# A change to a kernel

A Trainium2 kernel in Tile. Each change is traced through the code before it is run; then its result is given, and at the end why.

## The inputs

From the reference program:

~~~python
D_MODEL = 1024
BATCH = 1
SEQ = 256
DEPTH = 1
CHUNK = 64
D_SSM = D_MODEL // 2
SSM_GROUP = 16
N_GROUPS = D_SSM // SSM_GROUP
STATE = 64
N_HEADS = 8
HEAD_DIM = 64
D_ATTN = N_HEADS * HEAD_DIM
D_IN = D_SSM + 3 * D_ATTN
D_FF = 4 * D_MODEL
Q_BLOCK = 128
EPS = 1e-6
DT_MIN = 1e-3
DT_MAX = 1e-1
DEPTH_2 = 2
CONF_WIDTH = 512
CONF_KERNEL = 31
SC_WIDTH = 512
SC_KERNEL = 3
MLA_HEADS = 8
QK_NOPE = 64
QK_ROPE = 32
V_HEAD = 64
Q_LORA = 384
KV_LORA = 256
MLA_WIDTH = MLA_HEADS * V_HEAD
ROPE_THETA = 10000.0
N_BRANCH = 3
LN_EPS = 1e-5
RMS_EPS = 1e-6
DEEPNORM_ALPHA = (2 * DEPTH_2) ** 0.25
DEEPNORM_BETA = (8 * DEPTH_2) ** -0.25
ADA_SCALE = 0.5
IN_SIZES = (2 * CONF_WIDTH, CONF_WIDTH, 3 * SC_WIDTH, SC_WIDTH, Q_LORA, KV_LORA, QK_ROPE, MLA_WIDTH, N_BRANCH * D_MODEL)
D_IN_2 = 2 * CONF_WIDTH + CONF_WIDTH + 3 * SC_WIDTH + SC_WIDTH + Q_LORA + KV_LORA + QK_ROPE + MLA_WIDTH + N_BRANCH * D_MODEL
_drawn_inputs = setup_inputs
def setup_inputs(seed=0):
    out = dict(first_inputs(seed))
    for name, value in second_inputs(seed + 1).items():
        if name != "x":
            out[name + "_2"] = value
    return out
def setup_inputs(seed=0):
    import zlib
    import numpy as np
    out = dict(_drawn_inputs(seed))
    spreads = {}
    factors = {'norm_mix': 5.242,
     'A_re': 200.0,
     'A_im': 3.214,
     'log_dt': 3.423,
     'B_re': 4.565,
     'B_im': 4.572,
     'C_re': 4.59,
     'C_im': 4.588,
     'b_glu': 8.0,
     'b_gate': 8.0,
     'norm_mlp': 3.313,
     'norm_final': 2.754,
     'b_ada_2': 8.0,
     'conv_a_w_2': 3.494,
     'conv_a_b_2': 8.0,
     'ln_a_g_2': 8.0,
     'ln_a_b_2': 8.0,
     'w_a_out_2': 3.21,
     'q_norm_g_2': 8.0,
     'kv_norm_g_2': 8.0,
     'w_uq_2': 8.0,
     'w_ukv_2': 4.176,
     'w_c_out_2': 4.274}
    for name, (base, spread) in spreads.items():
        noise = np.random.default_rng([zlib.crc32(name.encode()), seed]).standard_normal(out[name].shape)
        drawn = base * np.exp(spread * noise) if base else spread * noise
        out[name] = __import__('jax').numpy.asarray(drawn.astype(out[name].dtype))
    for name, factor in factors.items():
        out[name] = (out[name] * factor).astype(out[name].dtype)
    return out
~~~

## The kernel

This version passes the check below. Parts that the changes do not touch are left out, as marked.

~~~python
import math
from contextlib import ExitStack
import numpy as np
import concourse.bass as bass
import concourse.tile as tile
from concourse import mybir
F32 = mybir.dt.float32
F32R = mybir.dt.float32r
I32 = mybir.dt.int32
AF = mybir.ActivationFunctionType
ALU = mybir.AluOpType
PSUM = bass.MemoryType.PSUM
ADD, SUB, MUL, MAX, MIN = ALU.add, ALU.subtract, ALU.mult, ALU.max, ALU.min
P = 128
T = 256
D = 1024
KT = 8
MAGIC = 1.5 * 2.0**23
# ... lines 19 to 22 left out
TWO_PI = 2.0 * math.pi
NLAYER = 2
def _cols(v):
    return np.ascontiguousarray(v.reshape(-1, P).T)
def _wblk(w, c0, c1, k0=0, k1=None):
    k1 = w.shape[0] if k1 is None else k1
    b = w[k0:k1, c0:c1].reshape((k1 - k0) // P, P, c1 - c0)
    return b.transpose(1, 0, 2).reshape(P, -1)
class Pack:
    def __init__(self):
        self.parts, self.at, self.n = [], {}, 0
    def add(self, name, a):
        a = np.asarray(a)
        a = a.reshape(P, -1)
        self.at[name] = (self.n, a.shape[1])
        self.n += a.shape[1]
        self.parts.append(a)
    def array(self):
        return np.ascontiguousarray(np.concatenate(self.parts, axis=1))
def layout(inp):
    g = {k: np.asarray(v) for k, v in inp.items()}
    arrays = {}
    x = g["x"][0]
    arrays["xT"] = np.ascontiguousarray(x.T.reshape(KT, P, T).transpose(1, 0, 2))
    def ssm(a):
        return a.reshape(16, 2 * 64).T
    p1 = Pack()
    p1.add("A_re", ssm(g["A_re"][0]))
    p1.add("A_im", ssm(g["A_im"][0]))
    p1.add("log_dt", ssm(np.broadcast_to(g["log_dt"][0][:, None], (32, 64))))
    p1.add("norm_mix", _cols(g["norm_mix"][0]))
    p1.add("iota", np.broadcast_to(np.arange(64, dtype=np.float32), (P, 64)))
    p1.add("c", _cols(g["c_2"][0]))
    p2, pb = Pack(), Pack()
    for n in ("B_re", "B_im"):
# ... lines 58 to 65 stand in the diff
    s = np.arange(T)[None, :]
    m05 = np.concatenate([(s[:, :P] < q), (s < q + P)], axis=1).astype(np.float32) * np.float32(0.5)
    pb.add("m05", m05)
    big = np.where(s - P <= q, 0.0, BIG).astype(np.float32)
    p2.add("big", big)
    d1 = np.zeros((P, 386), np.float32)
    d1[:, 128] = 1.0
    d1[:, 385] = 1.0
    pb.add("d1", d1)
    perm = np.zeros((P, P), np.float32)
    for m in range(P):
        i = m % 32
        if i < 16:
            perm[m + 16, m] = -1.0
        else:
            perm[m - 16, m] = 1.0
    p2.add("perm", perm)
    inv = (10000.0 ** (-np.arange(0, 32, 2, dtype=np.float64) / 32)).astype(np.float32)
    p2.add("inv", np.tile(inv, 8).reshape(P, 1))
    pb.add("b_gate", _cols(g["b_gate"][0]))
    pb.add("b_glu", _cols(g["b_glu"][0]))
    p2.add("norm_mlp", _cols(g["norm_mlp"][0]))
    p2.add("norm_final", _cols(g["norm_final"]))
    p3 = Pack()
    for l in range(NLAYER):
        p3.add(f"b_ada{l}", _cols(g["b_ada_2"][l]))
        p3.add(f"caw{l}", g["conv_a_w_2"][l].reshape(31, 4, P).transpose(2, 1, 0))
        p3.add(f"cab{l}", _cols(g["conv_a_b_2"][l]))
        p3.add(f"lag{l}", _cols(g["ln_a_g_2"][l]))
        p3.add(f"lab{l}", _cols(g["ln_a_b_2"][l]))
        p3.add(f"cbw{l}", g["conv_b_w_2"][l].reshape(3, 4, P).transpose(2, 1, 0))
        p3.add(f"qng{l}", _cols(g["q_norm_g_2"][l]))
        p3.add(f"kvg{l}", _cols(g["kv_norm_g_2"][l]))
        p3.add(f"lng{l}", _cols(g["ln_g_2"][l]))
        p3.add(f"lnb{l}", _cols(g["ln_b_2"][l]))
    packs = {"p1": p1, "pb": pb, "p2": p2, "p3": p3}
    for k, p in packs.items():
        arrays[k] = p.array()
    arrays["pos"] = np.ascontiguousarray(g["positions_2"])
    chunks = []
    def put(kind, kt, cols, a):
        assert a.shape == (P, kt * cols), (kind, a.shape, kt, cols)
        chunks.append((kind, kt, cols, a))
# ... lines 109 to 124 left out
    for l in range(NLAYER):
        wa = g["w_ada_2"][l]
        ada.append([("ada%d" % l, 1, 1024, _wblk(wa, 1024 * r, 1024 * r + 1024, P * k, P * k + P))
                    for r in range(3) for k in range(KT)])
    for i in range(32):
        put("ff1", 8, 128, _wblk(g["w_ff1"][0], 128 * i, 128 * i + 128))
        if i < 24:
            chunks.append(ada[0][i])
# ... lines 133 to 136 left out
    for l in range(NLAYER):
# ... lines 138 to 140 left out
        lat = np.concatenate([w[:, 3584:4224]] + [w[:, 4224:4256]] * 4, axis=1)
        colblk("lat", lat, 0, 768)
        colblk("cg", w, 4256, 4768)
        wq = g["w_uq_2"][l].reshape(384, 8, 96)
        wq = np.concatenate([wq[:, :, :64].reshape(384, 512), wq[:, :, 64:].reshape(384, 256)], axis=1)
        colblk("uq", wq, 0, 768, 256)
        wkv = g["w_ukv_2"][l].reshape(256, 8, 128)
        wkv = np.concatenate([wkv[:, :, :64].reshape(256, 512), wkv[:, :, 64:].reshape(256, 512)], axis=1)
        colblk("ukv", wkv, 0, 1024, 512)
        colblk("xb", w, 1536, 2048)
        colblk("gc", w, 2560, 3072)
        colblk("gb", w, 2048, 2560)
        colblk("bg", w, 3072, 3584)
        colblk("ag", w, 1024, 1536)
        for i in range(24):
            put("ml", 8, 128, _wblk(w, 4768 + 128 * i, 4896 + 128 * i))
            if l + 1 < NLAYER:
                chunks.append(ada[l + 1][i])
        for i in range(4):
            for n in ("w_a_out_2", "w_b_out_2", "w_c_out_2"):
                put("out", 4, 256, _wblk(g[n][l], 256 * i, 256 * i + 256))
        colblk("wo", g["w_o_2"][l], 0, 1024)
    meta, off, flat = [], 0, []
    for kind, kt, cols, a in chunks:
        meta.append((kind, kt, cols, off))
        flat.append(np.ascontiguousarray(a).reshape(-1))
        off += kt * cols * P
# ... lines 168 to 174 stand in the diff
        self.l_pool = es.enter_context(tc.tile_pool(name="wl", bufs=nsplit))
        self.nraw, self.nsplit = nraw, nsplit
        self.raw, self.hl = {}, {}
        self.n_dma = self.n_split = self.n_used = 0
    def load_to(self, n):
        while self.n_dma < min(n, len(self.meta)):
            i = self.n_dma
            kind, kt, cols, off = self.meta[i]
            F = kt * cols
            t = self.raw_pool.tile([P, F], F32, name=f"raw{i}", tag="raw")
            src = self.w[off:off + P * F].rearrange("(p f) -> p f", p=P)
            self.nc.sync.dma_start(t, src)
            self.raw[i] = t
            self.n_dma += 1
    def split_to(self, n):
        while self.n_split < min(n, len(self.meta)):
            i = self.n_split
            kind, kt, cols, _ = self.meta[i]
            self.n_split += 1
            if kind.startswith("ada"):
                continue
            self.load_to(i + 1)
            F = kt * cols
# ... lines 198 to 201 left out
            for a in range(0, F, step):
                s = slice(a, min(F, a + step))
                self.nc.scalar.copy(h[:, s], raw[:, s])
                self.nc.vector.tensor_tensor(l[:, s], raw[:, s], h[:, s].bitcast(F32), SUB)
            self.hl[i] = (h, l)
    def take(self, kind):
        i = self.n_used
        k, kt, cols, _ = self.meta[i]
# ... lines 210 to 215 left out
    def take_raw(self, kind):
        i = self.n_used
        assert self.meta[i][0] == kind, (i, self.meta[i], kind)
# ... lines 219 to 221 left out
    def ahead(self):
        cnt, j = 0, self.n_used
        while j < len(self.meta) and cnt < self.nsplit - 1:
            cnt += not self.meta[j][0].startswith("ada")
            j += 1
        lo = min([self.n_split] + list(self.raw))
        j = min(j, lo + self.nraw)
        self.split_to(j)
        lo = min([self.n_split] + list(self.raw))
        self.load_to(lo + self.nraw)
def program(nc, tc, aps, at, meta, out, dbg=None):
    with ExitStack() as es:
        _program(nc, tc, es, aps, at, meta, out, dbg or {})
def _program(nc, tc, es, aps, at, meta, out, dbg):
    V, A, G, PE = nc.vector, nc.scalar, nc.gpsimd, nc.tensor
    mm, act = PE.matmul, A.activation
    tt, ts, stt = V.tensor_tensor, V.tensor_scalar, V.scalar_tensor_tensor
    scan = V.tensor_tensor_scan
    const = es.enter_context(tc.tile_pool(name="const", bufs=1))
    hlp = es.enter_context(tc.tile_pool(name="hl", bufs=1))
    res = es.enter_context(tc.tile_pool(name="res", bufs=1))
    small = es.enter_context(tc.tile_pool(name="small", bufs=2))
    one = es.enter_context(tc.tile_pool(name="one", bufs=1))
    pmm = es.enter_context(tc.tile_pool(name="pmm", bufs=3, space=PSUM))
    psc = es.enter_context(tc.tile_pool(name="psc", bufs=2, space=PSUM))
    ptr = es.enter_context(tc.tile_pool(name="ptr", bufs=1, space=PSUM))
    pst = es.enter_context(tc.tile_pool(name="pst", bufs=1, space=PSUM))
    pada = es.enter_context(tc.tile_pool(name="pada", bufs=1, space=PSUM))
    uid = [0]
    def nm(s):
        uid[0] += 1
        return f"{s}_{uid[0]}"
    def debug(name, ap):
        if name in dbg:
            nc.sync.dma_start(dbg[name], ap)
    packs = {}
    def load_pack(pool, k):
        packs[k] = pool.tile([P, aps[k].shape[1]], F32, name="pk" + k)
        A.dma_start(packs[k], aps[k])
    def par(name):
        for k, t in packs.items():
            if name in at[k]:
                o, n = at[k][name]
                return t[:, o:o + n]
        raise KeyError(name)
    load_pack(const, "p1")
    xT = res.tile([P, KT, T], F32, name="xT", tag="resid")
    for q in range(2):
        nc.sync.dma_start(xT[:, 4 * q:4 * q + 4, :], aps["xT"][:, 4 * q:4 * q + 4, :])
    W = Weights(nc, tc, es, aps["w"], meta)
    W.load_to(2)
    b1s = ExitStack()
    b1 = b1s.enter_context(tc.tile_pool(name="b1", bufs=1))
    b1w = b1s.enter_context(tc.tile_pool(name="b1w", bufs=2))
    load_pack(b1, "pb")
    W.load_to(4)
    load_pack(const, "p2")
    ones = const.tile([P, P], F32, name="ones")
    ones32 = const.tile([P, 1], F32, name="ones32")
    halfpi = const.tile([P, 1], F32, name="halfpi")
    G.memset(ones, 1.0)
    G.memset(ones32, 1.0 / 32)
    G.memset(halfpi, math.pi / 2)
    ident = par("ident")
    tasks, deferred = [], []
    def defer(f, n=1):
        deferred.append([n, f])
    def tick():
# ... lines 290 to 295 left out
        for t in list(tasks):
            if next(t, StopIteration) is StopIteration:
                tasks.remove(t)
    def drain(gen=None):
        while (gen in tasks) if gen is not None else (tasks or deferred):
            tick()
    def mm3(ps, h, l, xh, xl, first, last):
        mm(ps, h, xh, start=first, stop=False)
        mm(ps, h, xl, start=False, stop=False)
        mm(ps, l, xh, start=False, stop=last)
    def hl_tiles(n, tag, pool=hlp):
        return (pool.tile([P, n, T], F32R, name=nm("H"), tag="H" + tag),
                pool.tile([P, n, T], F32R, name=nm("L"), tag="L" + tag))
    def mmtile():
        return pmm.tile([P, 2, T], F32, name=nm("mm"), tag="mm")
    def trtile():
        return ptr.tile([P, 512], F32, name=nm("tr"), tag="tr")
    def sctile():
        return psc.tile([P, 512], F32, name=nm("sc"), tag="sc")
# ... lines 315 to 318 left out
    def proj(kind, xh, xl, evac):
        ps = mmtile()
        ntile = 0
        while ntile < 2:
            h, l = W.take(kind)
            n = h.shape[1]
            for c in range(h.shape[2] // P):
                s = slice(c * P, c * P + P)
# ... lines 327 to 333 left out
    def rsqrt_n(a, n):
# ... lines 335 to 339 left out
        for _ in range(3):
            tt(t, cur, cur, MUL)
            stt(t, t, -0.5, a, MUL, MUL)
            stt(y, t, 1.5, cur, ADD, MUL)
# ... lines 344 to 347 left out
    def stat_mm(ps, src, k, n):
        nj = min(4, n)
        j = k % nj
        mm(ps[32 * j:32 * j + 32, :src.free_size()], ones[:, :32], src, start=k < nj, stop=k + nj >= n)
    def stat_rows(ps, parts):
        w = max(o for _, o in parts) + T
        sb = one.tile([P, 512], F32, name=nm("stsb"), tag="stsb")
        r = max(r for r, _ in parts)
        if len({r for r, _ in parts}) == 1:
            A.copy(sb[:r, :w], ps[:r, :w])
        else:
            for r, o in parts:
                A.copy(sb[:r, o:o + T], ps[:r, o:o + T])
        nar = trtile()
        i = 0
        for r, o in parts:
            for q in range(2):
                mm(nar[:, i:i + 1], sb[:r, o + q * P:o + q * P + P], ones32[:r, :], start=True, stop=True)
                i += 1
        return nar
    def bcast(cols):
        bs = []
        for i, c in enumerate(cols):
            b = one.tile([P, P], F32, name=nm("bc"), tag=f"bc{i}")
            ts(b, ones, c, None, MUL)
            bs.append(b)
        ps = trtile()
        for i, b in enumerate(bs):
            mm(ps[:, i * P:i * P + P], b, ident, start=True, stop=True)
        return ps
    def split_scaled(h, l, src, sc):
        act(h, src, AF.Copy, scale=sc)
        stt(l, src, sc, h.bitcast(F32), MUL, SUB)
    s5s = ExitStack()
    s5p = s5s.enter_context(tc.tile_pool(name="s5p", bufs=1))
    s5q = s5s.enter_context(tc.tile_pool(name="s5q", bufs=1))
    n16 = [P, 16]
    def t16(name):
        return s5p.tile(n16, F32, name=name)
    def exp_n(x, name):
        xc, k, r, p, o = (t16(name + c) for c in "xkrpo")
        ki = s5p.tile(n16, I32, name=name + "i")
        ts(xc, x, -87.0, 88.0, MAX, MIN)
        ts(k, xc, 1.0 / math.log(2.0), MAGIC, MUL, ADD)
        ts(k, k, MAGIC, None, SUB)
        stt(r, k, -0.693359375, xc, MUL, ADD)
        stt(r, k, 2.12194440e-4, r, MUL, ADD)
# ... lines 395 to 401 left out
    s5 = {}
    def s5_numbers():
        dt = exp_n(par("log_dt"), "ed")
        are, aim = par("A_re"), par("A_im")
        wr, wi, ph, r4x = (t16(n) for n in ("wr", "wi", "ph", "r4x"))
        tt(wr, are, dt, MUL)
        tt(wi, aim, dt, MUL)
        ts(ph, wi, 4.0 / TWO_PI, None, MUL)
        ts(r4x, wr, 4.0, None, MUL)
        s5["ph"] = ph
        s5["r4"] = exp_n(r4x, "e4")
        yield
        xr, xi = t16("xr"), t16("xi")
        ts(xr, wr, 1.0 / 256, -1.0, MUL, MAX)
        ts(xi, wi, 1.0 / 256, None, MUL)
        er, ei, t1, t2, t3 = (t16(n) for n in ("er", "ei", "e1", "e2", "e3"))
        pr, pi = t16("pr"), t16("pi")
        ts(pr, xr, 1.0 / 9, 1.0, MUL, ADD)
        ts(pi, xi, 1.0 / 9, None, MUL)
        for n in (8, 7, 6, 5, 4, 3, 2):
            stt(t1, xi, 1.0 / n, pi, MUL, MUL)
            stt(t2, xr, 1.0 / n, pr, MUL, MUL)
            stt(t3, xi, 1.0 / n, pr, MUL, MUL)
            stt(pi, xr, 1.0 / n, pi, MUL, MUL)
            stt(pr, t2, 1.0, t1, ADD, SUB)
            tt(pi, pi, t3, ADD)
        yield
        tt(t1, xr, pr, MUL)
        tt(t2, xi, pi, MUL)
        tt(er, t1, t2, SUB)
        tt(t1, xr, pi, MUL)
        tt(t2, xi, pr, MUL)
        tt(ei, t1, t2, ADD)
        for _ in range(8):
            ts(t3, er, 2.0, 2.0, MUL, ADD)
            tt(t2, ei, ei, MUL)
            stt(t1, er, 2.0, er, ADD, MUL)
            tt(er, t1, t2, SUB)
            tt(ei, t3, ei, MUL)
        yield
        d, cr, ci = t16("cd"), t16("cr"), t16("ci")
        tt(d, are, are, MUL)
        tt(t1, aim, aim, MUL)
        tt(d, d, t1, ADD)
        V.reciprocal(d, d)
        tt(t1, er, are, MUL)
        tt(t2, ei, aim, MUL)
        tt(cr, t1, t2, ADD)
        tt(t1, ei, are, MUL)
        tt(t2, er, aim, MUL)
        tt(ci, t1, t2, SUB)
# ... lines 453 to 562 stand in the diff
    n_gen = s5_numbers()
    next(n_gen)
    sqst = sttile()
    for k in range(KT):
        split_scaled(xh[:, k, :], xl[:, k, :], xT[:, k, :], gm[:, k:k + 1])
        if k % 2:
            next(n_gen, None)
    W.split_to(2)
    for _ in n_gen:
# ... lines 572 to 578 stand in the diff
            for q in (2 * p, 2 * p + 1):
                sq = small.tile([P, 2, T], F32, name=nm("sq"), tag="sq")
                act(sq, xT[:, 2 * q:2 * q + 2, :], AF.Square)
                sqs.append((q, sq))
            yield
            for q, sq in sqs:
                for c in range(2):
                    stat_mm(sqst, sq[:, c, :], 2 * q + c, KT)
        yield
        nar = stat_rows(sqst, [(P, 0)])
        a = col(2)
        ts(a, nar[:, 0:2], 1.0 / D, EPS, MUL, ADD)
        V.tensor_copy(rn, rsqrt_n(a, 2))
# ... lines 592 to 617 stand in the diff
    def evac_r(dst):
        cnt = [0]
        def f(ps):
            i = cnt[0]
            cnt[0] += 1
            for c in range(2):
                tt(dst[2 * i + c], ps[:, c, :], Rm, MUL)
# ... lines 625 to 631 stand in the diff
    vps = [mmtile().rearrange("p a b -> p (a b)") for _ in range(2)]
    for part in range(4):
        h, l = W.take("v")
        for t in range(2):
            s = slice(t * P, t * P + P)
            for k in range(2):
                kk = 2 * part + k
                mm(vps[t], xh[:, kk, s], h[:, k, :], start=kk == 0, stop=False)
                mm(vps[t], xl[:, kk, s], h[:, k, :], start=False, stop=False)
                mm(vps[t], xh[:, kk, s], l[:, k, :], start=False, stop=kk == KT - 1)
        W.ahead()
        if part < 3:
            tick()
    for t in range(2):
        act(vt[:, t, :], vps[t], AF.Copy, scale=rn[:, t:t + 1])
    tick()
# ... lines 648 to 654 stand in the diff
        G.memset(f[:, 385:386], 0.0)
    yah, yal = [], []
    def attn1():
        st = {}
        def scores(h):
            ps = sctile()
            s, i = slice(64 * (h % 2), 64 * (h % 2) + 64), h // 2
            mm(ps[:, 0:128], qT[i][s, 0:128], kT[i][s, 0:128], start=True, stop=True)
            mm(ps[:, 128:384], qT[i][s, 128:256], kT[i][s, :], start=True, stop=True)
            be = b1w.tile([P, 384], F32, name=nm("be"), tag="abe")
            act(be, ps[:, 0:384], AF.Tanh, scale=1.0 / 16)
            F = Fb[h % 2]
            stt(be, be, 1.0, par("m05"), ADD, MUL)
            ts(F[:, 0:128], be[:, 0:128], -1.0, 1.0, MUL, ADD)
            ts(F[:, 129:385], be[:, 128:384], -1.0, 1.0, MUL, ADD)
            pp = b1w.tile([P, 386], F32, name=nm("pp"), tag="app")
            scan(pp[:, ::-1], F[:, ::-1], par("d1")[:, ::-1], 0.0, MUL, ADD)
            tt(be[:, 0:128], be[:, 0:128], pp[:, 1:129], MUL)
            tt(be[:, 128:384], be[:, 128:384], pp[:, 130:386], MUL)
            st[h] = be
        def trans(h):
            w = st[h]
            wT = b1w.tile([P, 384], F32, name=nm("wT"), tag="awT", bufs=3)
            ps = sctile()
            for b in range(3):
                PE.transpose(ps[:, b * P:b * P + P], w[:, b * P:b * P + P], ident)
            A.copy(wT, ps[:, 0:384])
            st[h] = wT
        def av(h):
            wT = st.pop(h)
            if h % 2 == 0:
                st["o"] = trtile()
            ps = st["o"]
            o = slice(64 * (h % 2), 64 * (h % 2) + 64)
            d = slice(64 * h, 64 * h + 64)
            mm(ps[o, 0:128], vt[:, 0, d], wT[:, 0:128], start=True, stop=True)
            mm(ps[o, 128:256], vt[:, 0, d], wT[:, 128:256], start=True, stop=False)
            mm(ps[o, 128:256], vt[:, 1, d], wT[:, 256:384], start=False, stop=True)
            if h % 2:
                i = h // 2
                yah.append(b1.tile([P, T], F32R, name=f"yah{i}", tag=f"kT{i}"))
                yal.append(b1.tile([P, T], F32R, name=f"yal{i}", tag=f"qT{i}"))
                A.copy(yah[i], ps[:, :T])
                tt(yal[i], ps[:, :T], yah[i].bitcast(F32), SUB)
        for i in range(10):
            if i < 8:
                scores(i)
            if 1 <= i < 9:
                trans(i - 1)
            if i >= 3 and i % 2:
# ... lines 705 to 770 stand in the diff
    hbl = b1.tile([P, 4], F32, name="hbl")
    ts(hbg, par("b_gate"), 0.5, None, MUL)
    ts(hbl, par("b_glu"), 0.5, None, MUL)
    cnt_g = [0]
    def evac_gate(ps):
        i = cnt_g[0]
        cnt_g[0] += 1
        t = b1w.tile([P, 2, T], F32, name=nm("gt"), tag="gt")
# ... lines 779 to 787 stand in the diff
    for i in range(8):
        proj("gate", xh, xl, evac_gate)
    drain(at1)
    drain(s5g)
    debug("ya", yah[1].bitcast(F32))
    s5s.close()
    b1m = b1s.enter_context(tc.tile_pool(name="b1m", bufs=2))
    ysh, ysl = hl_tiles(4, "ys", b1m)
    cnt_l = [0]
    def evac_glu(ps):
        i = cnt_l[0]
        cnt_l[0] += 1
        t = b1w.tile([P, 2, T], F32, name=nm("gt"), tag="gt")
        for c in range(2):
            o = 2 * i + c
            act(t[:, c, :], ps[:, c, :], AF.Tanh, bias=hbl[:, o:o + 1], scale=0.5)
        s = slice(2 * i, 2 * i + 2)
        stt(t, t, 1.0, g2[:, s, :], ADD, MUL)
        split_scaled(ysh[:, s, :], ysl[:, s, :], t, 0.25)
    for _ in range(2):
        proj("glu", gh, gl, evac_glu)
    debug("ys", ysh.bitcast(F32))
    mh, ml = hl_tiles(KT, "8")
    for i in range(4):
        s = slice(2 * i, 2 * i + 2)
        t = b1w.tile([P, 2, T], F32, name=nm("gt"), tag="gt")
        t2 = b1m.tile([P, 2, T], F32, name=nm("gt2"), tag="gt2")
        def ev_a(ps, t=t, i=i):
            stt(t, gth[:, 8 + 2 * i:10 + 2 * i, :], 1.0, ps, ADD, MUL)
        def ev_s(ps, t=t, t2=t2, s=s):
            stt(t2, gth[:, s, :], 1.0, ps, ADD, MUL)
            tt(t, t, t2, ADD)
# ... lines 820 to 823 left out
    packs.pop("pb")
# ... lines 825 to 827 left out
    h1 = mp.tile([P, KT, T], F32, name="h1")
    nh, nl = hl_tiles(KT, "n", mp)
    hidh, hidl = hl_tiles(32, "hid", mp)
    RS = mp.tile([P, T], F32, name="RS")
    gml = par("norm_mlp")
    sqs = sttile()
    cnt_o = [0]
    def square_later(sqst, src, i):
        sq = small.tile([P, 2, T], F32, name=nm("sq"), tag="sq")
        act(sq, src, AF.Square)
        def later():
            for c in range(2):
                stat_mm(sqst, sq[:, c, :], 2 * i + c, KT)
        defer(later)
    def evac_out(ps):
        i = cnt_o[0]
        cnt_o[0] += 1
        s = slice(2 * i, 2 * i + 2)
# ... lines 846 to 849 left out
    for _ in range(4):
        proj("wout", mh, ml, evac_out)
    debug("h1", h1)
    load_pack(const, "p3")
    def mlp_stats():
        yield
        yield
        nar = stat_rows(sqs, [(P, 0)])
        a, b = col(2), col(2, "b")
        ts(a, nar[:, 0:2], 1.0 / D, EPS, MUL, ADD)
        V.reciprocal(b, a)
        yield
        ps = bcast([b[:, 0:1], b[:, 1:2]])
        A.copy(RS, ps[:, :T])
    ada = [const.tile([P, 24], F32, name=f"ada{l}") for l in range(NLAYER)]
    crep = const.tile([P, KT, 32], F32, name="crep")
    ca = small.tile([P, KT], F32, name="cact", tag="cact")
    act(ca, par("c"), AF.Tanh, scale=0.5)
    stt(ca, ca, 1.0, par("c"), ADD, MUL)
    ts(ca, ca, 0.5, None, MUL)
    V.tensor_copy(crep, ca.unsqueeze(2).broadcast_to([P, KT, 32]))
    ada_st = {"n": 0}
    def ada_step(l):
        i = ada_st["n"]
        ada_st["n"] = (i + 1) % 24
        r, k = divmod(i, KT)
        raw = W.take_raw(f"ada{l}")
        if k == 0:
            ada_st["ps"] = pada.tile([P, T], F32, name=nm("ada"), tag="ada")
        ps = ada_st["ps"]
        for j in range(4):
            mm(ps[32 * j:32 * j + 32, :], crep[:, k, :], raw[:, T * j:T * j + T], start=k == 0, stop=k == KT - 1)
        if k == KT - 1:
            sb = one.tile([P, T], F32, name=nm("adasb"), tag="adasb")
            A.copy(sb, ps)
            def later():
                tp = trtile()
                for b in range(2):
                    PE.transpose(tp[:, b * P:b * P + P], sb[:, b * P:b * P + P], ident)
                v = lambda ap: ap[:, 8 * r:8 * r + 8].rearrange("p (j b) -> p b j", b=2)
                tt(v(ada[l]), tp[:, :T].rearrange("p (b j s) -> p b j s", b=2, s=32)[:, :, :, 0],
                   v(par(f"b_ada{l}")), ADD)
# ... lines 892 to 896 left out
    V.tensor_copy(identr, ident)
    V.tensor_copy(bigr, par("big"))
    def rope_tables(pool):
        pi = pool.tile([P, T], I32, name="posi", tag="r")
        A.dma_start(pi, aps["pos"].broadcast_to([P, T]))
        an, k, ab = (pool.tile([P, T], F32, name=n, tag=g) for n, g in (("ang", "q"), ("angk", "q"), ("anga", "r")))
        V.tensor_copy(an, pi)
        ts(an, an, par("inv"), None, MUL)
        ts(k, an, 1.0 / TWO_PI, MAGIC, MUL, ADD)
        ts(k, k, MAGIC, None, SUB)
        c1 = 6.28125
        c2 = float(np.float32(round((TWO_PI - c1) * 2**22) / 2.0**22))
        c3 = TWO_PI - c1 - c2
        for c in (c1, c2, c3):
            stt(an, k, -c, an, MUL, ADD)
        ts(an, an, 3.1415925, -3.1415925, MIN, MAX)
        stt(ab, an, -1.0, an, MUL, MAX)
        act(sinr, an, AF.Sin)
        act(cosr, ab, AF.Sin, bias=halfpi, scale=-1.0)
    rope_tables(mw)
    tasks.append(mlp_stats())
    cnt_f = [0]
    def evac_ff1(ps):
        i = cnt_f[0]
        cnt_f[0] += 1
        s = slice(2 * i, 2 * i + 2)
# ... lines 923 to 925 left out
        act(q, r, AF.Square)
        V.tensor_copy(hidh[:, s, :], q)
        tt(hidl[:, s, :], q, hidh[:, s, :].bitcast(F32), SUB)
    nada = 0
    for i in range(16):
        ps = mmtile()
        for c in range(2):
            h, l = W.take("ff1")
            for k in range(KT):
                mm3(ps[:, c, :], h[:, k, :], l[:, k, :], nh[:, k, :], nl[:, k, :], k == 0, k == KT - 1)
# ... lines 936 to 942 left out
    h2 = res.tile([P, KT, T], F32, name="h2", tag="resid")
    sqf = sttile()
    for i in range(4):
        ps = mmtile()
        for c in range(2):
            for kc in range(4):
                h, l = W.take("ff2")
                for k in range(KT):
                    kk = 8 * kc + k
                    mm3(ps[:, c, :], h[:, k, :], l[:, k, :], hidh[:, kk, :], hidl[:, kk, :], kk == 0, kk == 31)
# ... lines 953 to 955 left out
        s = slice(2 * i, 2 * i + 2)
        t = mw.tile([P, 2, T], F32, name=nm("r"), tag="r")
        tt(t, ps, RS.unsqueeze(1).broadcast_to([P, 2, T]), MUL)
# ... lines 959 to 961 left out
    drain()
    debug("h2", h2)
    uh, ul = hl_tiles(KT, "8")
    s1, ga = col(KT, "s1"), col(KT, "ga")
    stt(s1, ada[0][:, 8:16], 1.0, par("norm_final"), ADD, MUL)
    ts(ga, par("norm_final"), ALPHA, None, MUL)
    nar = stat_rows(sqf, [(P, 0)])
    a = col(2)
    ts(a, nar[:, 0:2], 1.0 / D, EPS, MUL, ADD)
    y = rsqrt_n(a, 2)
    ps = bcast([y[:, 0:1], y[:, 1:2]])
    RF = small.tile([P, T], F32, name="RF", tag="RF")
    A.copy(RF, ps[:, :T])
    for k in range(KT):
        t = mw.tile([P, T], F32, name=nm("t"), tag="q")
        sh = ada[0][:, k:k + 1]
        stt(t, h2[:, k, :], s1[:, k:k + 1], RF, MUL, MUL)
        act(uh[:, k, :], t, AF.Identity, bias=sh)
        stt(ul[:, k, :], t, sh, uh[:, k, :].bitcast(F32), ADD, SUB)
    xa = h2
    for k in range(KT):
        stt(xa[:, k, :], h2[:, k, :], ga[:, k:k + 1], RF, MUL, MUL)
    ms.close()
    debug("xa", xa)
    for l in range(NLAYER):
# ... lines 987 to 994 left out
        def counted(f):
            cnt = [0]
            def g(ps):
                i = cnt[0]
                cnt[0] += 1
                f(ps, i, slice(2 * i, 2 * i + 2))
# ... lines 1001 to 1004 left out
        G.memset(apad[:, :, 0:30], 0.0)
        cw = lp.tile([P, 4, 31], F32, name=nm("cw"))
        ts(cw, par(f"caw{l}").rearrange("p (c k) -> p c k", k=31), 0.5, None, MUL)
        def half_tanh(dst):
            return counted(lambda ps, i, s: act(dst[:, s, :], ps, AF.Tanh, scale=0.5))
        ev = half_tanh(tha)
        for _ in range(2):
            proj("a2", uh, ul, ev)
        ev = counted(lambda ps, i, s: stt(apad[:, s, 30:286], tha[:, s, :], 1.0, ps, ADD, MUL))
        for _ in range(2):
# ... lines 1015 to 1017 left out
        def conv_a():
            n = 0
            for ct in range(4):
                o = CC[:, ct, 0, :]
                ts(o, apad[:, ct, 30:286], cw[:, ct, 30:31], par(f"cab{l}")[:, ct:ct + 1], MUL, ADD)
                for k in range(30):
                    stt(o, apad[:, ct, k:k + T], cw[:, ct, k:k + 1], o, MUL, ADD)
                    n += 1
                    if n % 4 == 0:
                        yield
                act(CC[:, ct, 1, :], o, AF.Square)
            yield
# ... lines 1030 to 1032 left out
            yield
            nar = stat_rows(st, [(P, 0), (P, T)])
            r4 = ln_cols(nar, 512)
            yield
            while not ready:
                yield
            ps = bcast(r4)
            RM = lp.tile([P, 512], F32, name=nm("RM"), tag="RM")
            A.copy(RM, ps)
            for hf in range(2):
                s = slice(2 * hf, 2 * hf + 2)
                b2 = lambda o: RM[:, o:o + T].unsqueeze(1).broadcast_to([P, 2, T])
                z, w = CC[:, s, 0, :], CC[:, s, 1, :]
                tt(z, z, b2(0), MUL)
                tt(z, z, b2(T), SUB)
                for ct in (2 * hf, 2 * hf + 1):
                    ts(CC[:, ct, 0, :], CC[:, ct, 0, :], par(f"lag{l}")[:, ct:ct + 1],
                       par(f"lab{l}")[:, ct:ct + 1], MUL, ADD)
                act(w, z, AF.Tanh, scale=0.5)
                yield
                stt(w, w, 1.0, z, ADD, MUL)
                tt(w, w, ags[:, s, :], MUL)
                split_scaled(yah2[:, s, :], yal2[:, s, :], w, 0.25)
        def ln_cols(nar, n):
# ... lines 1057 to 1059 left out
            stt(b, a[:, 2:4], LN_EPS, b, ADD, SUB)
# ... lines 1061 to 1064 left out
        kvhl = t4("kv", F32R)
# ... lines 1066 to 1068 left out
        def f_lat(ps, i, s):
            for c in range(2):
                t = 2 * i + c
                src = ps[:, c, :]
                if t == 5:
                    A.copy(kpe, src)
# ... lines 1075 to 1088 left out
        for _ in range(3):
# ... lines 1090 to 1113 left out
        for _ in range(2):
# ... lines 1115 to 1125 left out
        for _ in range(3):
# ... lines 1127 to 1156 left out
        def attn2():
            t1 = wtile("acc")
# ... lines 1159 to 1167 left out
            def scores(h):
# ... lines 1169 to 1186 left out
                ri = col(2, "ri")
# ... lines 1188 to 1231 left out
        for _ in range(2):
# ... lines 1233 to 1242 left out
        for _ in range(2):
            proj("gc", uh, ul, ev)
        ev = counted(lambda ps, i, s: tt(yb[:, s, :], ps, yb[:, s, :], MUL))
        for _ in range(2):
# ... lines 1247 to 1255 left out
        for _ in range(2):
            proj("bg", uh, ul, ev)
        ev = twice_silu(ags)
        for _ in range(2):
# ... lines 1260 to 1275 left out
        drain()
# ... lines 1277 to 1307 left out
        for _ in range(4):
            proj("wo", mh, ml_, ev)
        drain()
        nar = stat_rows(str_, [(P, 0), (P, T)])
        ps = bcast(ln_cols(nar, D))
# ... lines 1313 to 1348 left out
def kernel(**inputs):
    import concourse.bacc as bacc
    from concourse.bass_utils import run_bass_kernel_spmd
    arrays, at, meta = layout(inputs)
# ... lines 1353 to 1363 left out
~~~

## The check

Each version is built for the chip and then run in the instruction-level simulator with its race detector on. The run must end, and the outputs must be finite and agree with the reference within bounds. A version can fail by a data race, a semaphore race, a deadlock, NaN or inf, wrong values, a read of memory that it has not written, or a refusal by the build. The simulator fills memory that was never written with NaN and refuses most reads of bytes that still belong to an earlier tile. Tile gives a tile its slot at its first write; tiles of one tag take their slots in the order in which the code first writes them, while other ready work may be reordered; a deadlock over slots is found when the kernel is built.

## Change 1, to the kernel above

~~~diff
--- before.py
+++ after.py
@@ -58,8 +58,7 @@
         pb.add(n, g[n][0].reshape(16, P, 16).transpose(1, 0, 2))
     for n in ("C_re", "C_im"):
         pb.add(n, g[n][0].transpose(0, 2, 1).reshape(16, P, 16).transpose(1, 0, 2))
-    dsk = g["D_skip"][0].reshape(16, 32).T
-    pb.add("D", np.broadcast_to(dsk[None], (4, 32, 16)).reshape(P, 16))
+    pb.add("D", _cols(g["D_skip"][0]))
     p2.add("ident", np.eye(P, dtype=np.float32))
     pb.add("ident32", np.tile(np.eye(32, dtype=np.float32), (4, 1)))
     q = np.arange(P)[:, None]
@@ -168,7 +167,7 @@
     arrays["w"] = np.concatenate(flat)
     return arrays, {k: p.at for k, p in packs.items()}, meta
 class Weights:
-    def __init__(self, nc, tc, es, w, meta, nraw=6, nsplit=4):
+    def __init__(self, nc, tc, es, w, meta, nraw=5, nsplit=3):
         self.nc, self.w, self.meta = nc, w, meta
         self.raw_pool = es.enter_context(tc.tile_pool(name="wraw", bufs=nraw))
         self.h_pool = es.enter_context(tc.tile_pool(name="wh", bufs=nsplit))
@@ -453,110 +452,91 @@
         tt(cr, cr, d, MUL)
         tt(ci, ci, d, MUL)
         s5["coef"] = (cr, ci)
-        ar = t16("a1r")
-        ts(ar, er, 1.0, None, ADD)
-        pw = {1: (ar, ei)}
+        pr, pi = PW
+        V.memset(pr[:, :, 0], 1.0)
+        V.memset(pi[:, :, 0], 0.0)
+        ts(pr[:, :, 1], er, 1.0, None, ADD)
+        V.tensor_copy(pi[:, :, 1], ei)
         for n, (u, v) in ((2, (1, 1)), (3, (2, 1)), (4, (2, 2))):
-            qr, qi = t16(f"a{n}r"), t16(f"a{n}i")
-            tt(t1, pw[u][0], pw[v][0], MUL)
-            tt(t2, pw[u][1], pw[v][1], MUL)
-            tt(qr, t1, t2, SUB)
-            tt(t1, pw[u][0], pw[v][1], MUL)
-            tt(t2, pw[u][1], pw[v][0], MUL)
-            tt(qi, t1, t2, ADD)
-            pw[n] = (qr, qi)
-        s5["pw"] = pw
-    Zs = [[s5p.tile([P, 4, 4, 32], F32, name=f"Z{c}{i}") for c in "ri"] for i in range(2)]
-    Hs = [s5p.tile([P, 4, 5, 32], F32, name=f"Hc{c}") for c in "ri"]
-    MT = s5p.tile([P, 4, P], F32, name="MT")
-    DI = s5p.tile([P, 4, 32], F32, name="DI")
-    for z in Zs[0] + Zs[1] + Hs + [MT]:
+            tt(t1, pr[:, :, u], pr[:, :, v], MUL)
+            tt(t2, pi[:, :, u], pi[:, :, v], MUL)
+            tt(pr[:, :, n], t1, t2, SUB)
+            tt(t1, pr[:, :, u], pi[:, :, v], MUL)
+            tt(t2, pi[:, :, u], pr[:, :, v], MUL)
+            tt(pi[:, :, n], t1, t2, ADD)
+        ts(nPi, pi, -1.0, None, MUL)
+    PW = [s5p.tile([P, 16, 5], F32, name=f"PW{c}") for c in "ri"]
+    nPi = s5p.tile([P, 16, 5], F32, name="nPWi")
+    Zs = [s5p.tile([P, 2, 4, 4, 32], F32, name=f"Z{i}") for i in range(2)]
+    Hs = [s5p.tile([P, 2, 4, 5, 32], F32, name=f"Hc{i}") for i in range(2)]
+    KTs = [s5p.tile([P, 4, P], F32, name=f"KT{i}") for i in range(2)]
+    for z in Zs + Hs + KTs:
         G.memset(z, 0.0)
-    def masked(t, j):
-        return [(slice(0, 64), t[0:64, :, j, 0:16]), (slice(64, 128), t[64:128, :, j, 16:32])]
     def v16(name, q):
         return par(name).rearrange("p (t c) -> p t c", c=16)[:, 4 * q:4 * q + 4, :]
-    gt = G.tensor_tensor
-    def s5_phase(q):
+    rot = {}
+    def s5_phase():
+        sh = [P, 16, 64]
+        nsin, cosT = (s5p.tile(sh, F32, name=n) for n in ("nsin", "cosT"))
+        tt(nsin, s5["ph"].unsqueeze(2).broadcast_to(sh), par("iota").unsqueeze(1).broadcast_to(sh), MUL)
+        ts(cosT, nsin, MAGIC, MAGIC, ADD, SUB)
+        tt(nsin, nsin, cosT, SUB)
+        stt(cosT, nsin, -1.0, nsin, MUL, MAX)
+        w = 6.2831845
+        act(nsin, nsin, AF.Sin, scale=-w)
+        act(cosT, cosT, AF.Sin, bias=halfpi, scale=-w)
+        rot.update(cos=cosT, nsin=nsin)
+    TE = G
+    def s5_tables(q):
+        gt = TE.tensor_tensor
         sl = slice(4 * q, 4 * q + 4)
-        sh = [P, 4, 64]
-        fr, kk = s5q.tile(sh, F32, name=nm("fr"), tag="fr"), s5q.tile(sh, F32, name=nm("kk"), tag="kk")
-        cosT, nsin, D0 = (s5q.tile(sh, F32, name=nm(n), tag=n) for n in ("cosT", "nsin", "D0"))
-        tt(fr, s5["ph"][:, sl].unsqueeze(2).broadcast_to(sh), par("iota").unsqueeze(1).broadcast_to(sh), MUL)
-        ts(kk, fr, MAGIC, MAGIC, ADD, SUB)
-        tt(fr, fr, kk, SUB)
-        stt(kk, fr, -1.0, fr, MUL, MAX)
-        w = 6.2831845
-        act(nsin, fr, AF.Sin, scale=-w)
-        act(cosT, kk, AF.Sin, bias=halfpi, scale=-w)
-        V.tensor_copy(D0, s5["r4"][:, sl].unsqueeze(2).broadcast_to(sh))
-        V.memset(D0[:, :, 0:1], 0.0)
-        return cosT, nsin, D0
-    def cmul(q, ar, ai, br, bi, outr, outi):
-        sh = [P, 4, 16]
-        u = [s5q.tile(sh, F32, name=nm("cm"), tag=f"cm{i}") for i in range(4)]
-        bc = lambda ap: ap[:, 4 * q:4 * q + 4].unsqueeze(2).broadcast_to(sh)
-        ar, ai = bc(ar), bc(ai)
-        gt(u[0], ar, br, MUL)
-        gt(u[1], ai, bi, MUL)
-        gt(u[2], ar, bi, MUL)
-        gt(u[3], ai, br, MUL)
-        for s, o in outr:
-            gt(o, u[0][s], u[1][s], SUB)
-        for s, o in outi:
-            gt(o, u[2][s], u[3][s], ADD)
-    def spread(t, j, src):
-        for s, o in masked(t, j):
-            G.tensor_scalar(o, src[s], 1.0, 1.0, MUL, MUL)
-    def s5_in(q):
-        Zr, Zi = Zs[q % 2]
-        sh = [P, 4, 16]
-        cr, ci = s5["coef"]
-        Br, Bi = (s5q.tile(sh, F32, name=nm("Bb"), tag=n) for n in ("Bbr", "Bbi"))
-        full = slice(0, P)
-        cmul(q, cr, ci, v16("B_re", q), v16("B_im", q), [(full, Br)], [(full, Bi)])
-        spread(Zr, 3, Br)
-        spread(Zi, 3, Bi)
-        for j in (2, 1, 0):
-            a = s5["pw"][3 - j]
-            cmul(q, a[0], a[1], Br, Bi, masked(Zr, j), masked(Zi, j))
-    def s5_out(q):
-        Hr, Hi = Hs
-        Cr, Ci = v16("C_re", q), v16("C_im", q)
-        spread(Hr, 0, Cr)
-        spread(Hi, 0, Ci)
-        for n in (1, 2, 3, 4):
-            a = s5["pw"][n]
-            cmul(q, a[0], a[1], Cr, Ci, masked(Hr, n), masked(Hi, n))
-        gt(DI, par("ident32").unsqueeze(1).broadcast_to([P, 4, 32]),
-           par("D")[:, 4 * q:4 * q + 4].unsqueeze(2).broadcast_to([P, 4, 32]), MUL)
+        c16 = lambda ap: ap[:, sl].unsqueeze(2).broadcast_to([P, 4, 16])
+        Bb = s5q.tile([P, 2, 4, 16], F32, name=nm("Bb"), tag="Bb")
+        cr, ci = (c16(x) for x in s5["coef"])
+        Br, Bi, Cr, Ci = (v16(n, q) for n in ("B_re", "B_im", "C_re", "C_im"))
+        def tmp(n):
+            return [s5q.tile([P, 4, n, 16], F32, name=nm("cm"), tag=f"cm{i}") for i in range(2)]
+        u, v = (t[:, :, 0, :] for t in tmp(5))
+        gt(u, cr, Br, MUL)
+        gt(v, ci, Bi, MUL)
+        gt(Bb[:, 0], u, v, SUB)
+        u, v = (t[:, :, 0, :] for t in tmp(5))
+        gt(u, cr, Bi, MUL)
+        gt(v, ci, Br, MUL)
+        gt(Bb[:, 1], u, v, ADD)
+        def prod(out, n, p1, x1, p2, x2, op):
+            sh = [P, 4, n, 16]
+            u, v = (t[:, :, 0:n, :] for t in tmp(5))
+            bp = lambda p: p[:, sl, 0:n].unsqueeze(3).broadcast_to(sh)
+            bx = lambda x: x.unsqueeze(2).broadcast_to(sh)
+            gt(u, bp(p1), bx(x1), MUL)
+            gt(v, bp(p2), bx(x2), MUL)
+            for h in range(2):
+                s = slice(64 * h, 64 * h + 64)
+                gt(out[s, :, :, 16 * h:16 * h + 16], u[s], v[s], op)
+        Z, H = Zs[q % 2], Hs[q % 2]
+        prod(Z[:, 0], 4, PW[0], Bb[:, 0], PW[1], Bb[:, 1], SUB)
+        prod(Z[:, 1], 4, PW[0], Bb[:, 1], PW[1], Bb[:, 0], ADD)
+        prod(H[:, 0], 5, PW[0], Cr, PW[1], Ci, SUB)
+        prod(H[:, 1], 5, nPi, Cr, PW[0], Ci, SUB)
     def s5_pe_tables(q):
-        Zr, Zi = Zs[q % 2]
-        Hr, Hi = Hs
-        BT = []
-        for z in (Zr, Zi):
+        Z, H, KT = Zs[q % 2], Hs[q % 2], KTs[q % 2]
+        BT = s5q.tile([P, 2, 4, P], F32, name=nm("BT"), tag="BT")
+        for c in range(2):
             ps = trtile()
             for i in range(4):
-                PE.transpose(ps[:, i * P:i * P + P], z[:, i, :, :].rearrange("p j c -> p (j c)"), ident)
-            o = s5q.tile([P, 4, P], F32, name=nm("BT"), tag=f"BT{len(BT)}")
-            A.copy(o.rearrange("p t c -> p (t c)"), ps)
-            BT.append(o)
-        nZi = s5q.tile([P, 4, 32], F32, name=nm("nZi"), tag="nZi")
-        ts(nZi, Zi[:, :, 3, :], -1.0, None, MUL)
-        ps = trtile()
-        pv = ps.rearrange("p (t c) -> p t c", t=4)
+                PE.transpose(ps[:, i * P:i * P + P], Z[:, c, i].rearrange("p n c -> p (n c)"), ident)
+            A.copy(BT[:, c].rearrange("p t c -> p (t c)"), ps)
+        ps = sctile()
+        for c in range(2):
+            for i in range(4):
+                mm(ps[32 * i:32 * i + 32, 0:P], Z[:, c, i, 0, :], H[:, c, i, 0:4, :].rearrange("p n c -> p (n c)"),
+                   start=c == 0, stop=c == 1)
+        kv = ps[:, 0:P].rearrange("p (n c) -> p n c", n=4)
         for i in range(4):
-            for part, (lz, rh) in enumerate(((Zr[:, i, 3, :], Hr), (nZi[:, i, :], Hi))):
-                for j in range(4):
-                    mm(ps[32 * j:32 * j + 32, i * P + 32 * j:i * P + P], lz,
-                       rh[:, i, 0:4 - j, :].rearrange("p f c -> p (f c)"), start=part == 0, stop=part == 1)
-        for j in range(4):
-            s = slice(32 * j, 32 * j + 32)
-            e = A.copy if j % 2 else V.tensor_copy
-            e(MT[s, :, 32 * j:P], pv[s, :, 32 * j:P])
-        for j in range(4):
-            s = slice(32 * j, 32 * j + 32)
-            tt(MT[s, :, s], MT[s, :, s], DI[s], ADD)
+            s = slice(32 * i, 32 * i + 32)
+            A.copy(KT[s, 1:4, s], kv[s, 1:4, :])
+            stt(KT[s, 0, s], par("ident32")[s], par("D")[s, q:q + 1], kv[s, 0, :], MUL, ADD)
         return BT
     xh, xl = hl_tiles(KT, "8")
     gm = par("norm_mix")
@@ -572,7 +552,6 @@
         pass
     rn = b1.tile([P, 2], F32, name="rn_mix")
     Rm = b1.tile([P, T], F32, name="R_mix")
-    Rj = b1.tile([P, 64], F32, name="Rj")
     def mix_stats():
         for p in range(2):
             sqs = []
@@ -592,26 +571,25 @@
         yield
         ps = bcast([rn[:, 0:1], rn[:, 1:2]])
         A.copy(Rm, ps[:, :T])
-        for j in range(4):
-            s = slice(32 * j, 32 * j + 32)
-            V.tensor_copy(Rj[s, :], Rm[s, j::4])
     mix = mix_stats()
-    tasks.append(mix)
-    U = b1.tile([P, 16, 64], F32, name="U", tag="U")
-    Uv = U.rearrange("p (c j) m -> p c j m", j=4)
+    for _ in mix:
+        pass
+    uT = b1.tile([P, 4, T], F32, name="uT")
+    U = s5p.tile([P, 16, 64], F32, name="U")
+    Uv = U.rearrange("p (q i) m -> p q i m", i=4)
     cnt_u = [0]
     def evac_u(ps):
         pr = cnt_u[0]
         cnt_u[0] += 1
-        psv = ps.rearrange("p c (m j) -> p c j m", j=4)
-        for jt in range(4):
+        s = slice(2 * pr, 2 * pr + 2)
+        tt(uT[:, s, :], ps, Rm.unsqueeze(1).broadcast_to([P, 2, T]), MUL)
+        uv = uT[:, s, :].rearrange("p q (m j) -> p q j m", j=4)
+        for i in range(4):
             for j in range(4):
-                o = Uv[32 * j:32 * j + 32, 2 * pr:2 * pr + 2, jt, :]
-                i = psv[32 * jt:32 * jt + 32, :, j, :]
-                (A.copy if (jt + j) % 2 else V.tensor_copy)(o, i)
+                o = Uv[32 * (3 - j):32 * (3 - j) + 32, s, i, :]
+                A.copy(o, uv[32 * i:32 * i + 32, :, j, :])
     for _ in range(2):
         proj("u", xh, xl, evac_u)
-    drain(mix)
     kT = [b1.tile([P, T], F32, name=f"kT{i}", tag=f"kT{i}") for i in range(4)]
     qT = [b1.tile([P, T], F32, name=f"qT{i}", tag=f"qT{i}") for i in range(4)]
     vt = b1.tile([P, 2, 512], F32, name="vt")
@@ -625,7 +603,6 @@
         return f
     fk, fq = evac_r(kT), evac_r(qT)
     proj("k", xh, xl, fk)
-    tt(U, U, Rj.unsqueeze(1).broadcast_to([P, 16, 64]), MUL)
     proj("k", xh, xl, fk)
     proj("q", xh, xl, fq)
     proj("q", xh, xl, fq)
@@ -648,7 +625,6 @@
     debug("q", qT[1])
     debug("k", kT[1])
     debug("v", vt)
-    debug("U", U)
     Fb = [b1.tile([P, 386], F32, name=f"Fb{i}") for i in range(2)]
     for f in Fb:
         G.memset(f[:, 128:129], 0.0)
@@ -705,66 +681,57 @@
                 av(i - 3)
                 av(i - 2)
             yield
-    g2 = U.rearrange("p (q t) m -> p q (t m)", t=4)
+    g2 = uT
     gh, gl = hl_tiles(4, "g", b1)
     def s5_run():
-        sh = [P, 4, 64]
-        fl = lambda z: z.rearrange("p t m -> p (t m)")
+        sh = [P, 2, 4, 64]
         for q in range(4):
-            s = slice(4 * q, 4 * q + 4)
-            cosT, nsin, D0 = s5_phase(q)
+            sl = slice(4 * q, 4 * q + 4)
+            cosq = rot["cos"][:, sl].unsqueeze(1).broadcast_to(sh)
+            nsin = rot["nsin"][:, sl]
+            D0 = s5q.tile([P, 4, 64], F32, name=nm("D0"), tag="D0")
+            V.tensor_copy(D0, s5["r4"][:, sl].unsqueeze(2).broadcast_to([P, 4, 64]))
+            V.memset(D0[:, :, 0:1], 0.0)
+            BT = s5_pe_tables(q)
+            H, KT = Hs[q % 2], KTs[q % 2]
             yield
-            BT = s5_pe_tables(q)
-            Hr, Hi = Hs
-            yield
-            ps = sctile()
-            pv = ps.rearrange("p (c t m) -> p c t m", c=2, m=64)
+            pv = sctile().rearrange("p (c t m) -> p c t m", c=2, m=64)
             for c in range(2):
                 for i in range(4):
-                    mm(pv[:, c, i, :], BT[c][:, i, :], U[:, 4 * q + i, :], start=True, stop=True)
-            a, b, c, d = (s5q.tile(sh, F32, name=nm("sa"), tag=f"sa{i}") for i in range(4))
-            tt(a, pv[:, 0], cosT, MUL)
-            tt(b, pv[:, 1], nsin, MUL)
-            tt(c, pv[:, 1], cosT, MUL)
-            tt(d, pv[:, 0], nsin, MUL)
-            tt(a, a, b, SUB)
-            tt(c, c, d, ADD)
-            zr, zi = (s5q.tile(sh, F32, name=nm("sz"), tag=f"sz{i}") for i in range(2))
-            scan(fl(zr), fl(D0), fl(a), 0.0, MUL, ADD)
-            scan(fl(zi), fl(D0), fl(c), 0.0, MUL, ADD)
-            Xr, Xi = (s5q.tile(sh, F32, name=nm("X"), tag=f"X{i}") for i in range(2))
-            V.memset(Xr[:, :, 0:1], 0.0)
-            V.memset(Xi[:, :, 0:1], 0.0)
-            m0, m1 = slice(0, 63), slice(1, 64)
-            tt(a[:, :, m0], zr[:, :, m0], cosT[:, :, m0], MUL)
-            tt(b[:, :, m0], zi[:, :, m0], nsin[:, :, m0], MUL)
-            tt(c[:, :, m0], zr[:, :, m0], nsin[:, :, m0], MUL)
-            tt(d[:, :, m0], zi[:, :, m0], cosT[:, :, m0], MUL)
-            tt(Xr[:, :, m1], a[:, :, m0], b[:, :, m0], ADD)
-            tt(Xi[:, :, m1], c[:, :, m0], d[:, :, m0], SUB)
+                    mm(pv[:, c, i, :], BT[:, c, i, :], U[:, 4 * q + i, :], start=True, stop=True)
+            a, b, z = (s5q.tile(sh, F32, name=nm("sa"), tag=f"sa{i}") for i in range(3))
+            tt(a, pv, cosq, MUL)
+            tt(b[:, 0], pv[:, 1], nsin, MUL)
+            tt(b[:, 1], pv[:, 0], nsin, MUL)
+            tt(a[:, 0], a[:, 0], b[:, 0], SUB)
+            tt(a[:, 1], a[:, 1], b[:, 1], ADD)
+            fl = lambda z: z.rearrange("p t m -> p (t m)")
+            for c in range(2):
+                scan(fl(z[:, c]), fl(D0), fl(a[:, c]), 0.0, MUL, ADD)
+            tt(a, z, cosq, MUL)
+            tt(b[:, 0], z[:, 1], nsin, MUL)
+            tt(b[:, 1], z[:, 0], nsin, MUL)
+            tt(a[:, 0], a[:, 0], b[:, 0], ADD)
+            tt(a[:, 1], a[:, 1], b[:, 1], SUB)
             yield
-            yield
-            yT = s5q.tile([P, T], F32, name=nm("yT"), tag="yT")
-            yv = yT.rearrange("p (m f) -> p f m", f=4)
-            py = sctile().rearrange("p (t m) -> p t m", m=64)
-            for i in range(4):
-                mm(py[:, i, :], Hr[:, i, 1:5, :].rearrange("p f c -> p (f c)"), Xr[:, i, :], start=True, stop=False)
-                mm(py[:, i, :], Hi[:, i, 1:5, :].rearrange("p f c -> p (f c)"), Xi[:, i, :], start=False, stop=False)
-                mm(py[:, i, :], MT[:, i, :], U[:, 4 * q + i, :], start=False, stop=True)
-            for jt in range(4):
-                for f in range(4):
-                    (A.copy if (jt + f) % 2 else V.tensor_copy)(
-                        yv[32 * jt:32 * jt + 32, f, :], py[32 * f:32 * f + 32, jt, :])
-            if q < 3:
-                s5_out(q + 1)
+            py = sctile()[:, 0:T].rearrange("p (f m) -> p f m", m=64)
+            uv = uT[:, q, :].rearrange("p (m j) -> p j m", j=4)
+            for n in range(4):
+                mm(py[:, n:4, :], KT[:, n, :], uv[:, 0:4 - n, :], start=n == 0, stop=False)
+            for f in range(4):
+                for c in range(2):
+                    for i in range(4):
+                        mm(py[32 * i:32 * i + 32, f, 1:64], H[:, c, i, f + 1, :], a[:, c, i, 0:63],
+                           start=False, stop=f == 3 and c == 1)
             if q < 2:
-                s5_in(q + 2)
-            y, g = yT, g2[:, q, :]
-            act(g, y, AF.Square)
+                s5_tables(q + 2)
+            y, g = py.rearrange("p f m -> p m f"), g2[:, q, :]
+            gv = g.rearrange("p (m f) -> p m f", f=4)
+            act(gv, y, AF.Square)
             ts(g, g, 0.044715, 1.0, MUL, ADD)
-            tt(g, g, y, MUL)
+            tt(gv, gv, y, MUL)
             act(g, g, AF.Tanh, scale=math.sqrt(2.0 / math.pi))
-            stt(g, g, 1.0, y, ADD, MUL)
+            stt(gv, gv, 1.0, y, ADD, MUL)
             split_scaled(gh[:, q, :], gl[:, q, :], g, 0.5)
     gth = b1.tile([P, 16, T], F32, name="gth")
     hbg = b1.tile([P, 16], F32, name="hbg")
@@ -779,9 +746,9 @@
         tt(t, ps, Rm.unsqueeze(1).broadcast_to([P, 2, T]), MUL)
         for c in range(2):
             act(gth[:, 2 * i + c, :], t[:, c, :], AF.Tanh, bias=hbg[:, 2 * i + c:2 * i + c + 1], scale=0.5)
-    s5_in(0)
-    s5_out(0)
-    s5_in(1)
+    s5_phase()
+    s5_tables(0)
+    s5_tables(1)
     at1, s5g = attn1(), s5_run()
     tasks.append(at1)
     tasks.append(s5g)
~~~

### Trace

1. The diff in order, without judgement.
 - Layout: `D` becomes `_cols(D_skip)`, [128,4] instead of [128,16].
 - Weights: `nraw` 6→5, `nsplit` 4→3.
 - `s5_numbers` writes powers 0..4 into `PW` [P,16,5] and `nPi`. `Zs`, `Hs` and `KTs` each become two buffers. `s5_phase` builds whole `nsin`/`cosT`. `s5_tables` replaces `s5_in`/`s5_out`. `s5_pe_tables` builds `BT` (tag BT) and block-diagonal `KT`, in one tr and one sc bank.
 - `Rj` goes, `mix` is run at once, `uT` is added, and `U` moves to `s5p` with another row order.
 - `s5_run` is rewritten, with tags D0, sa0..2 and two sc tiles per trip, and `g2 = uT`.
 - The calls become `s5_phase(); s5_tables(0); s5_tables(1)`.

2. Names first. Does `KT` as a buffer hide the constant 8? It is assigned only inside `s5_pe_tables` and `s5_run`, and is local to each. `mix_stats` and the `range(KT)` loops stay on the global. `PW` and `nPi` are bound after the definition of `s5_numbers` but before `n_gen = s5_numbers()`. The generator's later rebinding of `pr, pi` comes after the series has used the t16 tiles.

3. Powers. Column 0 is 1+0i and column 1 is (er+1, ei). n=2 uses (1,1), n=3 uses (2,1), n=4 uses (2,2); each source column is written earlier. `nPi` is written last, over all five columns, so every column is defined before `s5_tables` reads it.

4. `prod`, q=0, n=4: `bp` is [P,4,4,16] with a zero last step, and `bx` has a zero middle step. `u` is 0:4 of a 5-deep tile. The output is `out[s, :, :, 16h:16h+16]`, [64,4,4,16], in rows 0–63 and then 64–127. These are three free dimensions plus the partitions. The Trainium skill, "SBUF", keeps the channel count apart from the step/count pairs, and the VectorE operand page gives tensor_tensor three 3-D patterns, so three free dimensions fit. All operands are in SBUF, as GpSimd needs. For n=5 the tile is full. The unwritten off-half columns hold the `G.memset(z, 0.0)` zeros.

5. Temporaries: `tmp(5)` rotates cm0/cm1 with one buffer each. Each pair is consumed by the combining `gt` before the next `tmp` is first written, so no earlier tile is read after its successor. `Bb` is last read by the second Z product, before the next `s5_tables` call. No slot cycle appears.

6. Does U match the new Z order? Z slot n now holds A^n·B, so BT contraction row 32n+c carries power n. `evac_u` puts time 4m+j in rows 32(3-j), hence n = 3-j. For j=0 that is rows 96–127, power 3; for j=3, rows 0–31, power 0. `Uv[..., s, i, :]` and `uv[32i.., :, j, :]` are both [32,2,64], with tile 4q+i. Every U row is written over i, j and pr. `Rm` is ready because `for _ in mix: pass` runs the whole generator first. Inside it the sq tiles of p=0 are read by `stat_mm` before those of p=1 are made.

7. Signs. H[:,1] = nPi·Cr − Pr·Ci = −Im(C·A^n). The kernel block is Re·Re + Bi·(−Im), the real part of the product. The state part: a0 = zr·cos + zi·nsin as before, and a1 = zi·cos − zr·nsin, the negative of the old Xi, paired with the negated H. The shift: `py[..., f, 1:64]` takes `a[..., 0:63]` with H slot f+1, so m=0 gets no state, replacing the old zero column of X.

8. `KT`: `ps[32*i:..., 0:P]` takes Z slot 0 and H slots 0:4. c=0 starts and c=1 accumulates, each i in its own quadrant, so by "PSUM" no start clears another's bits. `A.copy(KT[s,1:4,s], ...)` is [32,3,32]. The `stt` has ident32[s] and D[s,q:q+1] in SBUF in the same quadrant and only one PSUM tensor. D's row p, column q is channel 128q+p, which matches KT's row. Off-diagonal blocks are memset to zero.

9. `py` accumulation, q=0. n=0 with start covers all 256 columns and 128 partitions: bits are cleared, then all set. n=1 writes f=1..3 from u of j=0..2, n=2 f=2..3 from j=0..1, n=3 f=3 from j=0; this is K_n·u_{f-n}. Then 4·2·4 = 32 state matmuls write [32,63] without start and accumulate. Only f=3, c=1 has stop. Is reading f=0 unfinished? The four stops close each quadrant of the bank, and the skill says `last_mm` has no observable effect on hardware. Every column holds written data.

10. Reuse of `uT` as `g2`: `act(gv, y, Square)` overwrites `uT[:, q, :]` after the n matmuls have read it; that write-after-read is in the traced tile accesses. q+1 uses another slice. `U`, read by the next trip, is now separate. The GELU chain reads `y` from the bank as the only PSUM input in `tt` and `stt`. `evac_glu` reads `g2` after `s5s.close()`, but `uT` lives in `b1`.

11. Double buffers: trips 0 and 1 use tables 0 and 1. Trip 0 calls `s5_tables(2)` after its H reads, trip 1 calls `s5_tables(3)`; trips 2 and 3 build none. KTs[0] is rewritten in trip 2 after trip 0's matmuls. BT, D0 and sa0..2 are each dead before the next trip writes them. sc tiles are never held across a yield, and tr is released by the copies, so attn1 can interleave.

12. Weights with 5/3: initial `load_to(4)` ≤ 5 and `split_to(2)` ≤ 3. `ahead` splits at most two non-ada chunks beyond `n_used` and loads to lo+5, so live raws are at most 5. The interior of `take` is left out.

13. Space at the s5 peak. s5p changes: old 8192+5120+2048+512+448 = 16320; new 8192+10240+4096+960+8192+4096 = 35776. s5q: 20480 → 14336. b1: −304. Weights: −4096−8192 at 1024-word chunks. Net +720 bytes. Printed total: const about 9492, hl 16384, res 8192, small about 6400, one 5120, weights 45056, b1 52048, b1w 14864, s5p 37568, s5q 14336, together 209460. The usable space is about 208 KiB, leaving about 3.4 KB; omitted tiles could narrow this but none is seen to exceed it.

14. Phase tables: |fr| goes to cosT before `nsin` is overwritten by Sin; the arguments have the same form as before. One V op on [P,16,64] is 4096 bytes per table.

15. Weighing: no ordering, value or uninitialized-read fault follows from the printed lines. The riskiest new access is the mixed accumulation in `py`, closed by the full-width n=0 start. The remaining doubt is the small SBUF margin and the left-out lines. The forecast is a pass.

Verdict before the run: it passes the check (chance of passing: 77 in 100).

### Result

The version passed the check.

## Why change 1 passed

A near version read memory that it had not written, or went out of bounds:

~~~text
RuntimeError: Attempt to read data for sbuf tensor R_mix_375 (id: 61) accessed memory that's uninitialized
~~~

From that version to this one:

~~~diff
--- before.py
+++ after.py
@@ -573,5 +573,6 @@
         A.copy(Rm, ps[:, :T])
     mix = mix_stats()
-    tasks.append(mix)
+    for _ in mix:
+        pass
     uT = b1.tile([P, 4, T], F32, name="uT")
     U = s5p.tile([P, 16, 64], F32, name="U")
@@ -590,5 +591,4 @@
     for _ in range(2):
         proj("u", xh, xl, evac_u)
-    drain(mix)
     kT = [b1.tile([P, T], F32, name=f"kT{i}", tag=f"kT{i}") for i in range(4)]
     qT = [b1.tile([P, T], F32, name=f"qT{i}", tag=f"qT{i}") for i in range(4)]
@@ -723,5 +723,5 @@
                     for i in range(4):
                         mm(py[32 * i:32 * i + 32, f, 1:64], H[:, c, i, f + 1, :], a[:, c, i, 0:63],
-                           start=False, stop=c == 1)
+                           start=False, stop=f == 3 and c == 1)
             if q < 2:
                 s5_tables(q + 2)
~~~

The place most easily broken is the first read of `Rm`. The old `evac_u` copied raw PSUM into `U`, and the scaling by `Rj` came after `drain(mix)`. The new `evac_u` multiplies by `Rm` at once: `tt(uT[:, s, :], ps, Rm.unsqueeze(1)...)`. `Rm` is written only by `A.copy(Rm, ps[:, :T])`, the last statement of `mix_stats`, behind four yields, so the generator must be advanced five times. In the passing version `for _ in mix: pass` runs all of it before either `proj("u", xh, xl, evac_u)`.

The near version had `tasks.append(mix)` there and `drain(mix)` only after both `u` projections. The ticks inside `proj` are left out, but the message shows they did not finish the generator in time: `R_mix_375` "accessed memory that's uninitialized". `R_mix` is the name of `Rm`; the reader is likely the `tt` in `evac_u`, since the message names no instruction. Tile orders conflicting accesses as the code issues them, so it cannot put a write issued later ahead of this read. The deciding rule comes from the code's issue order, with the message confirming it: the statement that writes a tile must be issued before the statement that reads it.

The trace in hindsight. The forecast was right. Step 6 decided it: "`Rm` is ready because `for _ in mix: pass` runs the whole generator first". That is what the near version lacked at the read of `R_mix`, although step 15 ranked the `py` accumulation as riskier. One number in step 13 is false. Its net of +720 bytes recounts as written, but its `b1` of 52048 is 512 bytes short: pack `pb` is 1850 words (`m05` alone is 384), or 7400 bytes, and with the other printed tiles `b1` comes to 52560. The total as step 13 adds it is then 209972 of about 208 KiB, a margin of less than 3 KB and not 3.4, with the parts for `small`, `one` and `const` resting partly on left-out tiles. The slip does not change the forecast. The run settles that doubt: the build found room. Step 12 left the interior of `take` open; the run found no fault or deadlock there. The pass proves nothing about the chip.

To carry over. When a consumer that used to run after a drain is moved into an evacuation callback, check that the generator writing its operand has been advanced past that write before the first callback is issued.
